# A change to a kernel

A Trainium2 kernel in raw Bass. Each change is traced through the code before it is run; then its result is given, and at the end why.

## The inputs

From the reference program:

~~~python
D_MODEL = 1024
BATCH = 1
SEQ = 256
DEPTH = 2
CHUNK = 64
N_A_LAYERS = DEPTH // 2
N_B_LAYERS = DEPTH - N_A_LAYERS
RWKV_HEAD = 64
RWKV_HEADS = D_MODEL // RWKV_HEAD
DECAY_LORA = 64
A_LORA = 64
GATE_LORA = 160
LNX_EPS = 64e-5
DA_HEAD_DIM = 64
DA_HEADS = D_MODEL // (2 * DA_HEAD_DIM)
DA_V_DIM = 2 * DA_HEAD_DIM
ROPE_DIM = DA_HEAD_DIM // 4
ROPE_THETA = 500000.0
Q_BLOCK = 128
SUBLN_EPS = 1e-5
D_FF = ((8 * D_MODEL + 3 * 256 - 1) // (3 * 256)) * 256
NORM_EPS = 1e-6
DEPTH_2 = 1
GRID_W = 64
CTX_LEN = 256
HG_DIM = 128
HG_WIDTH = D_MODEL // 2
HG_HEADS = HG_WIDTH // HG_DIM
MLP_WIDTH = D_MODEL - HG_WIDTH
MLP_HEADS = 4
MLP_DIM = MLP_WIDTH // MLP_HEADS
MLP_CHUNK = 128
SCAN_CHUNK = 32
MIX_WIDTH = HG_WIDTH + MLP_WIDTH
PROJ_WIDTH = 5 * HG_WIDTH + 2 * MLP_WIDTH
D_FF_2 = 2816
CONV_W = 3
EPS = 1e-6
_drawn_inputs = setup_inputs
def setup_inputs(seed=0):
    out = dict(first_inputs(seed))
    for name, value in second_inputs(seed + 1).items():
        if name != "x":
            out[name + "_2"] = value
    return out
def setup_inputs(seed=0):
    import zlib
    import numpy as np
    out = dict(_drawn_inputs(seed))
    spreads = {}
    factors = {'rw_w1': 3.411,
     'rw_w2': 3.428,
     'rw_lnx_w': 4.044,
     'kv_g': 3.62,
     'k_norm_g': 5.536,
     'da_q_norm_g': 5.339,
     'da_lam_q2': 3.422,
     'da_subln_g': 5.789,
     'ctx_2': 8.0,
     'c_ctx_2': 8.0,
     'b_ada_2': 3.47,
     'norm_mix_2': 2.689,
     'norm_ffn_2': 2.844,
     'hg_norm_2': 6.037,
     'sgu_norm_g_2': 4.995,
     'sgu_norm_b_2': 8.0,
     'b_spatial_2': 5.621,
     'conv_b_2': 8.0}
    for name, (base, spread) in spreads.items():
        noise = np.random.default_rng([zlib.crc32(name.encode()), seed]).standard_normal(out[name].shape)
        drawn = base * np.exp(spread * noise) if base else spread * noise
        out[name] = __import__('jax').numpy.asarray(drawn.astype(out[name].dtype))
    for name, factor in factors.items():
        out[name] = (out[name] * factor).astype(out[name].dtype)
    return out
~~~

## The kernel

This version passes the check below. Parts that the changes do not touch are left out, as marked.

~~~python
import concourse.bass as bass
from concourse import mybir
from contextlib import ExitStack
import math
import numpy as np
F32 = mybir.dt.float32
F32R = mybir.dt.float32r
I32 = mybir.dt.int32
ALU = mybir.AluOpType
ACT = mybir.ActivationFunctionType
AXX = mybir.AxisListType.X
P = 128
D = 1024
KT = D // P
S = 256
TT = S // P
CH = 64
FF = 2816
FT = FF // P
LEV = 7
SQUARE = 5
SQ = 32
# ... lines 23 to 61 left out
CONS = [("ident", P), ("ones", P), ("head_sum", P), ("right_left", LEV * P), ("left_right", LEV * P), ("score_mask", 4 * P), ("centre", P), ("later", P), ("near", P), ("joins", (SQUARE - 1) * SQ), ("rope_swap", P), ("cos", S), ("sin", S)]
# ... lines 63 to 117 left out
def build(nc, wide, down, x_t, ctx_t, cols, cons, rows, w_sp, out):
    with ExitStack() as ctx:
# ... lines 120 to 128 left out
        def sem(name):
            if name not in sems:
                sems[name] = ctx.enter_context(nc.semaphore(name))
            return sems[name]
# ... lines 133 to 163 left out
        def place(key, among=tuple(range(NBANK))):
# ... lines 165 to 199 left out
        place(("norm", 0))
        plan_proj("k")
        for i in range(4):
            place(("l1", i))
        unit_job("lora1", 0, 0, ("l1", 3))
        unit_job("lora1", 0, 1, ("l1", 3))
        for cb in range(KT):
            place(("l2", cb))
        def plan_r(p, among):
            place(("r", p), among)
            unit_job("r", p // 2, p % 2, ("r", p))
        plan_tokens("v", 0, [("v", 0), ("v", 1)])
        place(("kksum", 0))
        plan_r(0, tuple(range(NBANK)))
        plan_tokens("v", 1, [("v", 2), ("v", 3)])
        for p, pair in enumerate(PAIRS):
            nxt = p + 1 < len(PAIRS)
            for g in pair:
                for j in range(4):
                    place(("sc", g, j), SCORE_BANKS)
            if p == 0:
                for what in ("bonus", "bkt", "vt"):
                    place((what, 0), SIDE_BANKS)
            if nxt:
                plan_r(p + 1, SIDE_BANKS)
            else:
# ... lines 226 to 232 stand in the diff
                    place(("kksum", p + 1), SIDE_BANKS)
                elif l == 1:
                    for j in range(p):
                        place(("yvar", j), SIDE_BANKS)
            for what in ("q0", "sa0", "st", "q1", "sa1", "yt"):
                for g in pair:
                    place((what, g), CHAIN_BANKS)
                if what in AFTER and nxt:
                    place((AFTER[what], p + 1), SIDE_BANKS)
                if what in ("sa0", "q1") and p >= 2:
                    place(("l2g", 2 * (p - 2) + (what == "q1")), SIDE_BANKS)
        place_at(("yc", 3), 4)
        place_at(("yvar", 3), 5)
        for i in range(4):
            place_at(("o", i), (6, 7, 0, 1)[i])
            unit_job("o", i // 2, i % 2, ("o", i))
        place(("norm", 1))
        plan_ffn(0, lambda c: [("norm", 2)] if c == 10 else ())
        place(("norm", 3))
        plan_proj("ak")
        plan_proj("aq")
        for n in ("aksum", "aqsum"):
            for j in range(4):
                place((n, j))
        plan_tokens("av", 0, [("av", 0), ("av", 1)])
        for n, among in (("akrot", (0, 1, 2, 3)), ("aqrot", (6, 7, 4, 5))):
# ... lines 259 to 304 left out
        for l in range(LEV):
# ... lines 306 to 332 left out
        def bank_of(key):
            return banks[jobs[key][0]]
# ... lines 335 to 337 left out
        def wait_freed(eng, key):
            b, use = jobs[key]
            eng.wait_ge(free[b], use + 1)
# ... lines 341 to 373 left out
        HIGH_BUF = {"mix0": 10, "mix4": 8, "mix5": 11, "y": 4, "ffn0": 1, "hc": 10, "hkv": 1, "hq": 3,
                    "ao": 2, "ffn1": 1, "hx": 1, "mix": 6, "ffn2": 1}
        def value_of(name):
            return buf[LOW_BUF[name]]
        def low_of(name):
            return part[LOW_BUF[name]]
        def high_of(name):
            return part[HIGH_BUF[name]]
        def part_value(name, j):
            return 4 * SPLITS.index(name) + j + 1
        TAPS = [(i, j) for i in range(3) for j in range(3)]
        ROWS_X, GRID = S // 64, 64
        h_t, hh_t = buf[0], buf[1]
        k_t, r_t, a_t, w_t, g_t, v_tok = buf[4], buf[5], buf[6], buf[7], buf[3], buf[9]
        lora = buf[2]
        lora_wa, lora_g = buf[9], buf[8]
        kk_t, b_t = buf[0], buf[1]
        grow_p, bk_tok, cum_p = (flat(buf[2])[:, 512 * i:512 * (i + 1)] for i in (0, 2, 3))
        y_t = buf[7]
        v_tokf = v_tok[:, :, :].rearrange("p (t a) b -> p t (a b)", t=TT)
        scores = [buf[10][:, :, :].rearrange("p (j a) b -> p j (a b)", j=4),
                  buf[11][:, :, :].rearrange("p (j a) b -> p j (a b)", j=4)]
        y_sq = buf[1]
        def chain_parts(g):
            t = work[:, g % 2]
            return t[:, 0, :], t[:, 1, :], t[:, 2, :], t[:, 3, 0:P], t[:, 3, P:2 * P]
        def left_of(g):
# ... lines 401 to 406 stand in the diff
        buffers_free = {5: [("k", 3)], 4: [("l1", 0)]}
        NORM_SQ = [buf[4], buf[9], buf[9], buf[9], buf[10], buf[9], buf[10], buf[9]]
        ak_t, aq_t, ao_t = buf[4], buf[6], buf[9]
        k_sq, q_sq, ao_sq = buf[7], buf[9], buf[3]
        av_tok = buf[5][:, :, :].rearrange("p (t a) b -> p t (a b)", t=TT)
        turn_t = buf[8]
        prob = buf[7][:, :, :].rearrange("p (w i q) n -> p w i (q n)", w=2, i=2)
        Q_COLS = [slice(0, P), slice(P, 3 * P)]
        prob_t = buf[8][:, :, :].rearrange("p (w a) n -> p w (a n)", w=2)
        def act_value(f):
            return buf[2][:, f % ACTS, :]
        def act_low(f):
            return part[2][:, f % ACTS, :]
        def act_high(f):
            return part[5][:, f % ACTS, :]
        def wait_act_slot(eng, n, f):
            if f >= ACTS:
                wait_unit(eng, UNIT_NO[(f"dn{n}", (f - ACTS) // 2, 0)])
        def gate_tmp(f):
            return buf[8][:, f % 4, :]
        def grid(f):
            return buf[8][:, 4 + 2 * (f % 2):6 + 2 * (f % 2), :].rearrange("p a b -> p (a b)")[:, 0:6 * 66].rearrange("p (r c) -> p r c", c=66)
        ctx_r = buf[11]
        f_c = work[:, 0, :, :].rearrange("p (d t) n -> p d t n", d=2)
        v_c = work[:, 1, 0:2, :]
        k_c = buf[10][:, :, :].rearrange("p (d t a) n -> p d t (a n)", d=2, t=TT)
# ... lines 433 to 436 left out
        block_decay = [f_x] + [flat(buf[10])[:, 2 * D - (2 * D >> l - 1):2 * D - (2 * D >> l)].rearrange("p (h n) -> p h n", h=2 * HG) for l in range(1, LEV + 1)]
# ... lines 438 to 469 left out
        with nc.Block() as block:
            @block.sync
            def _(sp):
# ... lines 473 to 497 left out
            @block.tensor
            def _(pe):
                mm = nc.tensor.matmul
                def open_bank(key):
                    b, use = jobs[key]
                    if use > 0:
                        pe.wait_ge(free[b], use)
                    return banks[b]
                def close(ins, key):
                    ins.then_inc(full[jobs[key][0]], 1)
# ... lines 508 to 518 left out
                def tile_of(name, kt, tok=slice(0, S)):
# ... lines 520 to 522 left out
                def norm(n):
                    bank = open_bank(("norm", n))
# ... lines 525 to 528 left out
                    close(last, ("norm", n))
# ... lines 530 to 545 left out
                def project(name, x):
                    for c in range(2):
                        for j in range(2):
                            w = arrived(name, c, j)
                            bank = open_bank((name, 2 * c + j))
                            close(unit_columns(bank, w, x, c + j == 0), (name, 2 * c + j))
                def tokens(stage, i, keys, x, first, which=(0, 1)):
                    for half in which:
                        w = arrived(stage, i, half)
                        if not half:
                            for t in range(TT):
                                open_bank(keys[t])
                        both = [(k, t) for k in range(KT // 2) for t in range(TT)] if first else [(k, t) for t in range(TT) for k in range(KT // 2)]
                        for k, t in both:
# ... lines 560 to 562 left out
                            last = split_mm(bank_of(keys[t])[:, :], tile_of(x, kt, slice(t * P, (t + 1) * P)), [z[:, k, :] for z in w],
                                            kt == 0, kt == KT - 1)
                            if kt == KT - 1:
                                close(last, keys[t])
                        if not half:
                            last.then_inc(sem("unit_used"), 1)
                def sums_over(name, lhs, src, before):
                    for j in range(4):
                        before(j)
                        bank = open_bank((name, j))
                        close(mm(bank[:, :], lhs, piece(src, j), start=True, stop=True), (name, j))
                def gate_up(n, c):
                    for i in range(2):
                        w = arrived(f"gu{n}", c, i)
                        key = ("gu", n, 2 * c + i)
                        bank = open_bank(key)
                        close(unit_columns(bank, w, f"ffn{n}", c + i == 0), key)
# ... lines 580 to 585 left out
                def down_pair(n, c):
                    w = arrived(f"dn{n}", c, 0)
                    if c == 0:
                        for j in range(KT // 2):
                            open_bank(("dn", n, j))
# ... lines 591 to 595 left out
                def feed_forward(n, after_gate=lambda c: None, after_first=lambda: None):
# ... lines 597 to 602 left out
                    for cb in range(KT):
# ... lines 604 to 609 left out
                        if cb % 2:
                            close(last, ("dn", n, cb // 2))
                pe.wait_ge(sem("con_in"), 16)
                pe.wait_ge(sem("x_squares"), 1)
                bank = open_bank(("norm", 0))
                close(mm(bank[:, 0:S], const("ones"), NORM_SQ[0][:, 0, :], start=True, stop=True), ("norm", 0))
# ... lines 616 to 619 left out
                for i, (c0, m, src) in enumerate([(0, 64, 1), (64, 64, 2), (128, 128, 3), (256, 32, 3)]):
                    bank = open_bank(("l1", i))
# ... lines 622 to 625 left out
                    close(last, ("l1", i))
# ... lines 627 to 629 left out
                for cb in range(KT):
                    bank = open_bank(("l2", cb))
# ... lines 632 to 634 left out
                    close(last, ("l2", cb))
                def key_sum(p):
                    pe.wait_ge(sem("kk_sq"), p + 1)
                    bank = open_bank(("kksum", p))
                    close(mm(bank[:, :], const("head_sum"), piece(b_t, p), start=True, stop=True), ("kksum", p))
                def project_r(p):
                    w = arrived("r", p // 2, p % 2)
                    bank = open_bank(("r", p))
                    close(unit_columns(bank, w, "mix4", p == 0), ("r", p))
                def bonus_sum(p):
                    pe.wait_ge(sem("bonus_in"), p + 1)
                    bank = open_bank(("bonus", p))
                    close(mm(bank[:, :], const("head_sum"), piece(a_t, p), start=True, stop=True), ("bonus", p))
                def keys_by_token(p):
                    pe.wait_ge(sem("tilde_ready"), 4 * p + 3)
                    bank = open_bank(("bkt", p))
# ... lines 651 to 654 left out
                    close(last, ("bkt", p))
                def values_by_channel(p):
                    for t in range(TT):
                        wait_freed(pe, ("v", 2 * (p // 2) + t))
                    bank = open_bank(("vt", p))
# ... lines 660 to 663 left out
                    close(last, ("vt", p))
                def y_centre(j):
                    for g in (2 * j, 2 * j + 1):
                        wait_freed(pe, ("yt", g))
                    bank = open_bank(("yc", j))
                    close(mm(bank[:, :], const("centre"), piece(y_t, j), start=True, stop=True), ("yc", j))
                def y_variance(j):
                    pe.wait_ge(sem("y_sq"), j + 1)
                    bank = open_bank(("yvar", j))
                    close(mm(bank[:, :], const("head_sum"), piece(y_sq, j), start=True, stop=True), ("yvar", j))
                def o_tiles(i, kts):
                    w = arrived("o", i // 2, i % 2)
                    bank = bank_of(("o", i)) if kts[0] else open_bank(("o", i))
# ... lines 677 to 681 left out
                    if kts[-1] == KT - 1:
                        close(last, ("o", i))
                side = {"bonus": bonus_sum, "vt": values_by_channel, "bkt": keys_by_token}
                def gate_lora(j):
# ... lines 686 to 689 left out
                    bank = open_bank(("l2g", j))
# ... lines 691 to 694 left out
                    close(last, ("l2g", j))
# ... lines 696 to 700 left out
                for p, pair in enumerate(PAIRS):
                    nxt = p + 1 < len(PAIRS)
                    pe.wait_ge(sem("tilde_ready"), 4 * p + 4)
                    for g in pair:
                        for c in range(2):
                            for hd in range(2):
                                key = ("sc", g, 2 * c + hd)
                                bank = open_bank(key)
                                part = slice(hd * CH, hd * CH + CH)
                                tok = slice(c * P, (c + 1) * P)
                                at_, bt_, kt_, rt_ = (z[part, g, tok] for z in (kk_t, b_t, k_t, r_t))
                                mm(bank[:, 0:P], bt_, at_, start=True, stop=True)
                                mm(bank[CH:P, 0:CH], at_[:, CH:P], bt_[:, 0:CH], start=True, stop=True)
                                mm(bank[:, P:2 * P], bt_, rt_, start=True, stop=True)
                                mm(bank[:, 2 * P:3 * P], kt_, at_, start=True, stop=True)
                                close(mm(bank[:, 3 * P:4 * P], kt_, rt_, start=True, stop=True), key)
                    if p == 0:
                        bonus_sum(0)
                        keys_by_token(0)
                        values_by_channel(0)
                    if nxt:
                        project_r(p + 1)
                    else:
                        for j in range(p):
                            y_centre(j)
                    for l in range(1, LEV):
                        for g in pair:
                            near, far, xt, _, x = chain_parts(g)
                            if l <= SQUARE:
                                pe.wait_ge(sem(f"x_ready{g % 2}"), SQUARE * (g // 2) + l)
                            else:
                                wait_freed(pe, ("dx", g, SQUARE))
                            if l == SQUARE:
                                pe.wait_ge(sem(f"far_ready{g % 2}"), g // 2 + 1)
                            bank = open_bank(("y", g, l))
# ... lines 736 to 761 stand in the diff
                        if l == 1 and nxt:
                            key_sum(p + 1)
                        elif l == 1:
                            for j in range(p):
                                y_variance(j)
                    for what in ("q0", "sa0", "st", "q1", "sa1", "yt"):
                        for g in pair:
                            key = (what, g)
                            sc = scores[g % 2]
                            xt = work[:, g % 2, 2, :]
                            q0, sa0, st, q1 = (work[:, g % 2, 0, i * P:(i + 1) * P] for i in range(4))
                            sa1 = work[:, g % 2, 3, 0:P]
                            if what == "sa0":
                                wait_freed(pe, ("q0", g))
                                wait_freed(pe, ("dxt", g, LEV - 1))
                            elif what != "q0":
                                wait_freed(pe, ({"st": "sa0", "q1": "st", "sa1": "q1", "yt": "sa1"}[what], g))
                            if what == "st" and g == pair[0]:
                                wait_freed(pe, ("bkt", p))
                            if what == "q0" and g % 4 == 0:
                                for t in range(TT):
                                    wait_freed(pe, ("v", g // 2 + t))
                            bank = open_bank(key)
                            if what in ("q0", "q1"):
                                c = int(what[1])
                                if c:
                                    mm(bank[:, 0:P], kk_t[:, g, P:S], st, start=True, stop=False)
                                for hd in range(2):
                                    o = hd * CH
                                    last = mm(bank[:, o:o + CH], sc[:, 2 * c + hd, 2 * P:3 * P], v_tokf[:, c, g * P + o:g * P + o + CH],
                                              start=c == 0, stop=c == 0 or hd == 1)
                            elif what in ("sa0", "sa1"):
                                c = int(what[2])
                                for hd in range(2):
                                    o = hd * CH
                                    j = 2 * c + hd
                                    last = mm(bank[:, o:o + CH], xt[:, j * P:(j + 1) * P], (q0, q1)[c][:, o:o + CH], start=True, stop=True)
                            elif what == "st":
# ... lines 800 to 812 left out
                            close(last, key)
                        if what in AFTER and nxt:
                            side[AFTER[what]](p + 1)
                        if what in ("sa0", "q1") and p >= 2:
                            gate_lora(2 * (p - 2) + (what == "q1"))
# ... lines 818 to 839 left out
                def scores_of(h):
                    for i in range(2):
                        bank = open_bank(("s", h, i))
# ... lines 843 to 845 left out
                        close(last, ("s", h, i))
                def turn_probs(h):
                    pe.wait_ge(sem("prob_ready"), 2 * h + 2)
                    bank = open_bank(("pt", h))
                    for i in range(3):
                        last = nc.tensor.transpose(bank[:, i * P:(i + 1) * P], prob[:, h % 2, 0, i * P:(i + 1) * P], ident)
                    close(last, ("pt", h))
                def values(h):
                    wait_freed(pe, ("pt", h))
                    bank = open_bank(("ao", h))
                    t_ = prob_t[:, h % 2, :]
                    mm(bank[:, 0:S], av_tok[:, 0, h * P:(h + 1) * P], t_[:, 0:S], start=True, stop=False)
                    close(mm(bank[:, P:S], av_tok[:, 1, h * P:(h + 1) * P], t_[:, S:S + P], start=False, stop=True), ("ao", h))
                def context(pieces):
                    for d, half, t in pieces:
                        w = arrived("ctx", d, half)
                        key = ("ctx", d, t)
                        bank = bank_of(key) if half else open_bank(key)
                        for k in range(KT // 2):
                            kt = KT // 2 * half + k
                            wait_part("hc", kt)
                            last = split_mm(bank[:, :], tile_of("hc", kt, slice(t * P, (t + 1) * P)), [z[:, k, :] for z in w], kt == 0, kt == KT - 1)
                        if half:
                            close(last, key)
                        elif t == TT - 1:
                            last.then_inc(sem("unit_used"), 1)
                def sum_heads(j):
                    pe.wait_ge(sem("ao_sq"), j + 1)
                    bank = open_bank(("aosum", j))
                    close(mm(bank[:, :], const("ones"), piece(ao_sq, j), start=True, stop=True), ("aosum", j))
# ... lines 876 to 896 left out
                def context_states(c):
                    if c == 4:
                        pe.wait_ge(sem("ctx_log"), 1)
                        for d in range(2):
                            tri = const(("later", "score_mask")[d], (0, 2)[d] * P)
                            for t in range(TT):
                                bank = open_bank(("csum", d, t))
# ... lines 904 to 907 left out
                                close(last, ("csum", d, t))
                    if c == 7:
                        pe.wait_ge(sem("ctx_k"), 1)
                        for d in range(2):
                            bank = open_bank(("cstate", d))
# ... lines 913 to 916 left out
                            close(last, ("cstate", d))
                feed_forward(1, context_states)
                norm(5)
                def in_half(d, half):
# ... lines 921 to 924 left out
                    bank = open_bank(("in", d, half))
                    close(unit_columns(bank, w, "hx", d + half == 0), ("in", d, half))
                def level(l):
                    pe.wait_ge(sem("reach_ready"), l + 1)
                    for t in range(TT):
                        for dr in range(2):
                            bank = open_bank(("lv", l, dr, t))
# ... lines 932 to 934 left out
                            close(last, ("lv", l, dr, t))
                def gate_spatial():
                    pe.wait_ge(sem("vv_ready"), 1)
                    pe.wait_ge(sem("wsp_in"), 16)
                    for j in range(2):
                        bank = open_bank(("z", j))
# ... lines 941 to 945 left out
                        close(last, ("z", j))
                def mo_half(i, upper):
                    w = arrived("mo", i // 2, i % 2)
                    bank = bank_of(("mo", i)) if upper else open_bank(("mo", i))
# ... lines 950 to 954 left out
                    if upper:
                        close(last, ("mo", i))
# ... lines 957 to 960 left out
                for t in range(TT):
                    bank = open_bank(("diag", t))
                    tok = slice(t * P, (t + 1) * P)
                    for h in range(HG):
                        last = mm(bank[:, h * P:(h + 1) * P], k_sum[:, h, tok], q_x[:, h, tok], start=True, stop=True)
                    close(last, ("diag", t))
                for l in range(LEV):
# ... lines 968 to 972 left out
                pe.wait_ge(sem("reach_ready"), LEV + 1)
                for d in range(2):
                    bank = open_bank(("cross", d))
                    s_tok, t_tok = (slice(0, P), slice(P, S)) if d == 0 else (slice(P, S), slice(0, P))
                    for h in range(HG):
                        last = mm(bank[:, h * P:(h + 1) * P], reach_k[:, 4 * d + h, s_tok], reach_q[:, 4 * d + h, t_tok], start=True, stop=True)
                    close(last, ("cross", d))
# ... lines 980 to 984 left out
                for j in range(2):
                    bank = open_bank(("go", j))
# ... lines 987 to 993 left out
                    close(last, ("go", j))
                for i in range(1, MO_SPLIT):
                    mo_half(i, 0)
                for j in range(2):
                    pe.wait_ge(sem("go_sq"), j + 1)
                    bank = open_bank(("gsum", j))
                    close(mm(bank[:, :], const("ones"), o_sq[:, 2 * j:2 * j + 2, :].rearrange("p a b -> p (a b)"), start=True, stop=True),
# ... lines 1001 to 1008 left out
            @block.scalar
            def _(eng):
# ... lines 1011 to 1015 left out
                def release(ins, key):
                    ins.then_inc(free[jobs[key][0]], 1)
                def split_to(n):
                    while done[0] < min(n, len(UNITS)):
# ... lines 1020 to 1028 left out
                        raw, _, hi = unit_views(u)
                        act_(hi, raw, ACT.Copy).then_inc(sem("unit_high"), 1)
                def ahead(stage, i, half):
                    split_to(UNIT_NO[(stage, i, half)] + HIGHS + 1)
                def part_of(name, j):
                    eng.wait_ge(sem("part_raw"), part_value(name, j))
                    act_(piece(high_of(name), j), piece(value_of(name), j), ACT.Copy).then_inc(sem("part_high"), 1)
# ... lines 1036 to 1049 left out
                def proj_out(name, dst):
                    for j in range(4):
                        wait_full(eng, (name, j))
                        release(act_(piece(dst, j), bank_of((name, j))[:, :], ACT.Copy), (name, j))
                        ahead(name, j // 2, j % 2)
                def tokens_out(stage, c, keys, dst):
                    ahead(stage, c, 0)
                    for t in range(TT):
                        wait_full(eng, keys[t])
                        release(act_(dst(t), bank_of(keys[t])[:, :], ACT.Copy), keys[t])
# ... lines 1060 to 1068 left out
                def gate_high(n, f):
                    wait_freed(eng, ("gu", n, f))
                    wait_act_slot(eng, n, f)
                    act_(act_high(f), act_value(f), ACT.Copy).then_inc(sem("act_high"), 1)
# ... lines 1073 to 1111 left out
                def lora_in(i):
                    m, f = [(64, ACT.Tanh), (64, ACT.Copy), (128, ACT.Sigmoid), (32, ACT.Sigmoid)][i]
                    wait_full(eng, ("l1", i))
                    release(act_(lora[0:m, i, :], bank_of(("l1", i))[0:m, 0:S], f), ("l1", i))
                for j in range(4):
                    wait_full(eng, ("k", j))
                    release(act_(piece(k_t, j), bank_of(("k", j))[:, :], ACT.Copy), ("k", j))
# ... lines 1119 to 1125 left out
                lora_in(3)
                ahead("lora1", 0, 1)
                for cb in range(KT):
                    key = ("l2", cb)
                    wait_full(eng, key)
                    own.go(act_(w_t[:, cb, :], bank_of(key)[:, 0:S], ACT.Sigmoid, bias=pcol("w0", cb)))
                    release(act_(a_t[:, cb, :], bank_of(key)[:, S:2 * S], ACT.Sigmoid, bias=pcol("a0", cb)), key)
                def key_square(p):
                    eng.wait_ge(sem("kk_ready"), p + 1)
                    act_(piece(b_t, p), piece(kk_t, p), ACT.Square).then_inc(sem("kk_sq"), 1)
                def key_log(p):
                    wait_freed(eng, ("kksum", p))
                    own.go(act_(piece(b_t, p), piece(b_t, p), ACT.Ln))
                def key_root(p):
                    own.settle()
                    act_(piece(b_t, p), piece(b_t, p), ACT.Exp, scale=-0.5).then_inc(sem("kk_root"), 1)
                def units(g):
                    act_(squares(chain_parts(g)[2]), spread(ident, [P, 4, P]), ACT.Copy).then_inc(sem("unit_x"), 1)
                def far_blocks(g):
                    eng.wait_ge(sem("scores_in"), g + 1)
                    far = squares(chain_parts(g)[1])
                    own.go(act_(far[0:SQ, :, SQ:CH], scores[g % 2][0:SQ, :, SQ:CH], ACT.Copy))
                    act_(far[CH:CH + SQ, :, CH + SQ:P], scores[g % 2][CH:CH + SQ, :, CH + SQ:P], ACT.Copy).then_inc(sem(f"far_ready{g % 2}"), 1)
                def left_diagonal(g):
                    eng.wait_ge(sem(f"x_ready{g % 2}"), SQUARE * (g // 2) + SQUARE)
                    x = squares(chain_parts(g)[4])
                    for b in range(2):
# ... lines 1153 to 1161 stand in the diff
                    act_(send[:, 2 * p:2 * p + 2], send[:, 2 * p:2 * p + 2], ACT.Exp, scale=-DECAY_SCALE).then_inc(sem("decay_s"), 1)
                def decay_sums(p):
                    if p:
                        eng.wait_ge(sem("tilde_ready"), 4 * p)
                    act_(grow_p, cum_p, ACT.Exp, scale=-DECAY_SCALE).then_inc(sem("decay_r"), 1)
                    eng.wait_ge(sem("decay_r"), p + 1)
                    act_(cum_p, cum_p, ACT.Exp, scale=DECAY_SCALE).then_inc(sem("decay_bk"), 1)
                def side_out(what, p, dst):
                    key = (what, p)
                    wait_full(eng, key)
                    release(act_(dst, bank_of(key)[:, :], ACT.Copy), key)
                def y_square(j):
                    key = ("yc", j)
                    wait_full(eng, key)
                    act_(piece(y_sq, j), bank_of(key)[:, :], ACT.Square).then_inc(sem("y_sq"), 1)
                    release(act_(piece(y_t, j), bank_of(key)[:, :], ACT.Copy), key)
                def y_log(j):
                    key = ("yvar", j)
                    wait_full(eng, key)
                    release(act_(piece(y_sq, j), bank_of(key)[:, :], ACT.Ln, scale=1.0 / CH, bias=eps_lnx), key)
                def y_root(j):
                    wait_freed(eng, ("yvar", j))
                    act_(piece(y_sq, j), piece(y_sq, j), ACT.Exp, scale=-0.5).then_inc(sem("y_root"), 1)
                key_square(0)
                tokens_out("v", 0, [("v", 0), ("v", 1)], lambda t: v_tokf[:, t, 0:512])
                key_log(0)
                key_root(0)
                decay_now(0)
                decay_sums(0)
                side_out("r", 0, piece(r_t, 0))
                ahead("r", 0, 0)
                tokens_out("v", 1, [("v", 2), ("v", 3)], lambda t: v_tokf[:, t, 512:1024])
                for p, pair in enumerate(PAIRS):
                    nxt = p + 1 < len(PAIRS)
                    if p == 0:
                        for g in pair:
                            units(g)
                        side_out("bonus", 0, piece(a_t, 0))
                        side_out("bkt", 0, bk_tok)
                    if nxt:
                        side_out("r", p + 1, piece(r_t, p + 1))
                        key_square(p + 1)
                    else:
                        for j in range(p):
                            y_square(j)
                        log_table()
                    for l in range(1, LEV):
                        for g in pair:
# ... lines 1210 to 1216 stand in the diff
                            for g in pair:
                                far_blocks(g)
                        if l == SQUARE:
                            for g in pair:
                                left_diagonal(g)
                            own.settle()
                            for g in pair:
                                left_corner(g)
                        if nxt:
                            if l == 1:
                                ahead("r", (p + 1) // 2, (p + 1) % 2)
                            elif l == 2:
                                key_log(p + 1)
                            elif l == 3:
                                key_root(p + 1)
                            elif l == 4:
                                decay_now(p + 1)
                            elif l == 5:
                                decay_sums(p + 1)
                        elif l <= 3:
                            y_log(l - 1)
                        else:
                            y_root(l - 4)
                    for what in ("q0", "sa0", "q1", "sa1", "yt"):
                        for g in pair:
                            key = (what, g)
                            wait_full(eng, key)
                            if what == "yt":
                                dst, src = y_t[:, g, :], bank_of(key)[:, 0:S]
                            else:
                                i = {"q0": 0, "sa0": 1, "q1": 3}.get(what)
                                dst = work[:, g % 2, 3, 0:P] if i is None else work[:, g % 2, 0, i * P:(i + 1) * P]
                                src = bank_of(key)[:, 0:P]
                            release(act_(dst, src, ACT.Copy), key)
                        if what == "sa0" and nxt:
                            side_out("bonus", p + 1, piece(a_t, p + 1))
                        if what == "sa1" and nxt:
                            for g in PAIRS[p + 1]:
                                units(g)
                        if not nxt and what in ("sa0", "sa1"):
                            part_of("y", what == "sa1")
                    if nxt:
                        for g in pair:
# ... lines 1260 to 1299 left out
                for name, dst, sq in (("ak", ak_t, k_sq), ("aq", aq_t, q_sq)):
                    for j in range(5):
                        if j < 4:
                            wait_full(eng, (name, j))
                            release(act_(piece(dst, j), bank_of((name, j))[:, :], ACT.Copy), (name, j))
# ... lines 1305 to 1320 left out
                def move_pt(h):
                    wait_full(eng, ("pt", h))
                    release(act_(prob_t[:, h % 2, 0:3 * P], bank_of(("pt", h))[:, 0:3 * P], ACT.Copy), ("pt", h))
# ... lines 1324 to 1334 left out
                def context_out(pieces):
                    for d, half, t in pieces:
                        if half:
                            key = ("ctx", d, t)
                            wait_full(eng, key)
                            release(act_(v_c[:, t, :] if d == 2 else f_c[:, d, t, :], bank_of(key)[:, :], ACT.Copy), key)
# ... lines 1341 to 1365 left out
                def context_gates(c):
# ... lines 1367 to 1381 left out
                    if c == 7:
                        for d in range(2):
                            wait_full(eng, ("cstate", d))
                            release(act_(state[:, d, :], bank_of(("cstate", d))[:, :], ACT.Copy), ("cstate", d))
# ... lines 1386 to 1402 left out
                for l in range(LEV + 1):
# ... lines 1404 to 1409 left out
                    elif d == 5 and half:
                        for t in range(TT):
                            wait_full(eng, ("in", d, t))
                            release(act_(v_x[:, t, :], bank_of(("in", d, t))[:, :], ACT.Copy), ("in", d, t))
# ... lines 1414 to 1423 left out
                    if l == LEV - 1:
                        part_of("mix", 0)
                        part_of("mix", 1)
                for j in range(2):
                    key = ("go", j)
                    wait_full(eng, key)
                    release(act_(o_t[:, 2 * j:2 * j + 2, :].rearrange("p a b -> p (a b)"), bank_of(key)[:, :], ACT.Copy), key)
# ... lines 1431 to 1443 left out
                for f in range(FT):
# ... lines 1445 to 1448 left out
                    act_(grid(f)[:, 1:5, 1:65], bank_of(key)[:, S:2 * S].rearrange("p (r c) -> p r c", c=64), ACT.Copy).then_inc(sem("grid_in"), 1)
# ... lines 1450 to 1465 left out
            @block.gpsimd
            def _(pool):
# ... lines 1468 to 1516 left out
            @block.vector
            def _(eng):
# ... lines 1519 to 1521 left out
                def release(ins, key):
                    ins.then_inc(free[jobs[key][0]], 1)
# ... lines 1524 to 1584 left out
                def ffn(n, gname, between=lambda c: None):
                    norm_root((1, 4)[n])
                    norm_apply(resid, f"ffn{n}", lambda kt: pcol(gname, kt))
                    for f in range(FT):
                        ahead(f"gu{n}", f // 2, f % 2)
                        gated(n, f, slice(S, 2 * S))
# ... lines 1591 to 1610 left out
                def shifted(j):
                    two = slice(2 * j, 2 * j + 2)
# ... lines 1613 to 1679 left out
                def decay_ends(p):
                    own.settle()
                    two = slice(2 * p, 2 * p + 2)
# ... lines 1683 to 1698 left out
                def bonus_terms(p):
                    wait_freed(eng, ("r", p))
                    own.settle()
                    for kt in of_pair(p):
                        ins = v.scalar_tensor_tensor(a_t[:, kt, :], r_t[:, kt, :], pcol("r_k", kt), k_t[:, kt, :], ALU.mult, ALU.mult)
# ... lines 1704 to 1755 left out
                for p, pair in enumerate(PAIRS):
                    nxt = p + 1 < len(PAIRS)
                    for g in pair:
# ... lines 1759 to 1761 left out
                            if g >= 2:
                                wait_full(eng, ("yt", g - 2))
                            release(v.tensor_tensor(scores[g % 2][:, j, :], bank_of(key)[:, :], const("score_mask", 0, 512), ALU.mult), key)
                    def turned(g, back):
                        xt, x = squares(chain_parts(g)[2]), squares(chain_parts(g)[4])
                        for b in range(4):
                            r = slice(b * SQ, (b + 1) * SQ)
                            dst, src = (xt[r, :, r], x[r, :, :])[::-1 if back else 1]
                            ins = v.transpose(dst, src)
                            own.go(ins) if b < 3 else ins.then_inc(sem(f"{'x' if back else 'xt'}_ready{g % 2}"), 1)
                    for g in pair:
                        near, _, xt, _, _ = chain_parts(g)
                        eng.wait_ge(sem("unit_x"), g + 1)
                        for j in range(4):
                            wait_freed(eng, ("sc", g, j))
                        eng.sem_inc(sem("scores_in"), 1)
                        v.copy_predicated(squares(xt), spread(const("left_right"), [P, 4, P]).bitcast(I32), scores[g % 2][:, :, 0:P])\
                            .then_inc(sem(f"xt_ready{g % 2}"), 1)
                        own.go(v.tensor_tensor(squares(near), scores[g % 2][:, :, 0:P], spread(const("near"), [P, 4, P]), ALU.mult))
                        eng.wait_ge(sem(f"xt_ready{g % 2}"), SQUARE * (g // 2) + 1)
                        own.settle()
                        turned(g, True)
                    if nxt:
                        keys_raw(p + 1)
                    for l in range(1, LEV):
                        for g in pair:
                            if l < SQUARE:
# ... lines 1789 to 1795 stand in the diff
                                turned(g, False)
# ... lines 1797 to 1805 stand in the diff
                                key = ("dxt", g, l)
                                wait_full(eng, key)
                                wait_freed(eng, ("dx", g, SQUARE))
                                release(v.tensor_copy(work[0:CH, g % 2, 2, :].rearrange("p (j n) -> p j n", j=4)[:, :, CH:P],
                                                      bank_of(key)[0:CH, 0:4 * CH].rearrange("p (j n) -> p j n", j=4)), key)
                        if l == 1 and p == 0:
                            bonus_out(0)
                        if nxt:
                            if l == 1:
                                decay_scan(p + 1)
                            elif l == 2:
                                key_floor(p + 1)
                                decay_centre(p + 1)
                            elif l == 3:
                                decay_ends(p + 1)
                            elif l == 4:
                                keys_unit(p + 1)
                            elif l == 5:
                                keys_scaled(p + 1)
                                bonus_terms(p + 1)
                            else:
                                tilde_first(p + 1)
                                tilde_rest(p + 1)
                    if not nxt:
                        y_out(0)
                    eng.wait_ge(sem("decay_s"), p + 1)
                    for g in pair:
# ... lines 1833 to 2028 left out
                for d in (1, 2):
# ... lines 2030 to 2033 left out
                    four = slice(4 * d - 4, 4 * d)
                    ins = v.scalar_tensor_tensor(reach_q[:, four, :], q_x, HG_SCALE, f_x[:, four, :], ALU.mult, ALU.mult)
# ... lines 2036 to 2040 left out
                def reach_on(l, both=True):
                    b = 1 << l
                    own.settle()
                    for d in range(2):
                        decay = block_decay[l][:, 4 * d:4 * d + 4, :].rearrange("p h (n r) -> p (h n) r", r=2)
                        n = decay.shape[1]
                        near, far = (0, 1) if d == 0 else (1, 0)
                        q_far = halves(reach_q, d, b)[far]
                        k_near = halves(reach_k, d, b)[near]
                        own.go(v.tensor_tensor(q_far, q_far, decay[:, :, near:near + 1].to_broadcast([P, n, b]), ALU.mult))
                        if both:
                            own.go(v.tensor_tensor(k_near, k_near, decay[:, :, far:far + 1].to_broadcast([P, n, b]), ALU.mult))
# ... lines 2053 to 2095 left out
                def spatial_out():
                    for j in range(2):
                        key = ("z", j)
                        wait_full(eng, key)
                        for i in range(2):
                            h = 2 * j + i
                            dst = mix_t[:, h, :].rearrange("p (t n) -> p t n", t=TT)
                            ins = v.tensor_tensor(dst, bank_of(key)[:, i * S:(i + 1) * S].rearrange("p (t n) -> p t n", t=TT),
# ... lines 2104 to 2109 left out
                for l in range(LEV):
# ... lines 2111 to 2116 left out
                    if l + 2 <= LEV:
# ... lines 2118 to 2128 left out
                reach_on(LEV, False)
# ... lines 2130 to 2149 left out
                for j in range(4):
                    key = ("mo", j)
                    wait_full(eng, key)
                    for i in range(2):
                        kt = 2 * j + i
                        ins = v.scalar_tensor_tensor(resid[:, kt, :], bank_of(key)[:, i * S:(i + 1) * S], ada[:, 16 + kt, 0:1], resid[:, kt, :],
# ... lines 2156 to 2164 left out
                for f in range(FT):
# ... lines 2166 to 2169 left out
                    for n, (i, j) in enumerate(TAPS):
# ... lines 2171 to 2173 left out
                        ins = v.scalar_tensor_tensor(acc, view, pcol("conv_w", 9 * f + n), acc, ALU.mult, ALU.add)
                        own.step(ins) if n < 8 else ins.then_inc(sem("conv_done"), 1)
                    if f >= 1:
                        gated(2, f - 1, slice(0, S))
                    if f % 2 and f // 2 >= LAG:
                        ahead("dn2", f // 2 - LAG, 0)
                gated(2, FT - 1, slice(0, S))
# ... lines 2181 to 2186 left out
def constants():
# ... lines 2188 to 2190 left out
    lv = [((i >> (l + 1)) == (j >> (l + 1))) & ((i >> l) & 1 == 1) & ((j >> l) & 1 == 0) for l in range(LEV)]
# ... lines 2192 to 2195 left out
    z["near"] = (i < j) & (i // SQ == j // SQ)
    z["joins"] = np.concatenate([np.take_along_axis(m, i // SQ * SQ + np.arange(SQ)[None, :], 1) for m in lv[1:SQUARE]], 1)
# ... lines 2198 to 2213 left out
    return np.ascontiguousarray(np.concatenate([np.asarray(z[n], np.float32) for n, _ in CONS], 1))
# ... lines 2215 to 2232 left out
def layout(x):
# ... lines 2234 to 2258 left out
    made = {"wide": np.concatenate(wide, 0), "down": np.concatenate(down, 0), "x_t": tr(g["x"]), "ctx_t": tr(g["ctx_2"]),
            "cols": np.concatenate([cols[n] for n, _ in COLS], 1), "cons": constants(), "rows": rows.reshape(1, NROW),
# ... lines 2261 to 2273 left out
~~~

## The check

Each version is built for the chip and then run in the instruction-level simulator with its race detector on. The run must end, and the outputs must be finite and agree with the reference within bounds. A version can fail by a data race, a semaphore race, a deadlock, NaN or inf, wrong values, a read of memory that it has not written, or a refusal by the build. The simulator fills memory that was never written with NaN and refuses most reads of bytes that still belong to an earlier tile. The race detector takes semaphore waits and drains, with what follows from them, as order. Queue order serves between TensorE's matmuls and transposes, except in the row-tile case below; on another engine it does not order a compute instruction's write after an earlier compute instruction's read, whatever the distance. It also counts as data races, when nothing orders them, two engines on one PSUM bank and 32-partition quadrant, reads included; two matmuls from different row tiles of one tiling mode into one bank and quadrant; and two Pool instructions in which different Q7 cores both read or both write the same 16 partitions, the cores being counted from each operand's start partition. A wait on an engine's compute instruction covers its earlier compute instructions. Most reads of SBUF or PSUM bytes last written under another tensor's name are refused, padding included.

## Change 1, to the kernel above

~~~diff
--- before.py
+++ after.py
@@ -226,7 +226,7 @@
                 for j in range(p):
                     place(("yc", j), SIDE_BANKS)
             for l in range(1, LEV):
-                for what in ("y", "dx") if l < LEV - 1 else ("y", "dxt"):
+                for what in ("y", "dx") if l < SQUARE else ("y", "corner", "dx") if l < LEV - 1 else ("y", "dxt"):
                     for g in pair:
                         place((what, g, l), CHAIN_BANKS)
                 if l == 1 and nxt:
@@ -401,6 +401,10 @@
             return work[0:CH, g % 2, 3, 2 * P:4 * P].rearrange("p (j n) -> p j n", j=4)
         def wide_y(g):
             return work[0:CH, g % 2, 3, 0:4 * CH]
+        def own_cols(j):
+            return slice(j * (P - SQ), j * (P - SQ) + P)
+        def own_squares(t):
+            return t.rearrange("p (j n) -> p j n", j=4)[:, :, 0:SQ]
         def squares(t):
             return t.rearrange("p (j n) -> p j n", j=4)
         mix_of = [2, 1, 4, 5, 0, 3]
@@ -736,26 +740,29 @@
                             for j in range(4):
                                 s_ = slice(j * P, (j + 1) * P)
                                 if l < LEV - 1:
-                                    last = mm(bank[:, j * SQ:(j + 1) * SQ], (near if l < SQUARE else far)[:, s_], x[:, j * SQ:(j + 1) * SQ], start=True, stop=True)
+                                    last = mm(bank[:, own_cols(j)], (near if l < SQUARE else far)[:, s_], x, start=True, stop=True)
                                 else:
                                     last = mm(bank[0:CH, j * CH:(j + 1) * CH], scores[g % 2][CH:P, j, 0:CH], xt[CH:P, j * P + CH:(j + 1) * P], start=True, stop=True)
                             close(last, ("y", g, l))
                         for g in pair:
                             _, _, xt, y, _ = chain_parts(g)
                             wait_freed(pe, ("y", g, l))
-                            what = "dx" if l < LEV - 1 else "dxt"
-                            bank = open_bank((what, g, l))
                             if l <= SQUARE:
                                 pe.wait_ge(sem(f"xt_ready{g % 2}"), SQUARE * (g // 2) + l)
                             else:
-                                pe.wait_ge(sem(f"x_left{g % 2}"), g // 2 + 1)
+                                wait_freed(pe, ("corner", g, SQUARE))
+                            if l == SQUARE:
+                                bank = open_bank(("corner", g, l))
+                                for j in range(4):
+                                    last = mm(bank[0:CH, own_cols(j)], xt[:, j * P:j * P + CH], y, start=True, stop=True)
+                                close(last, ("corner", g, l))
+                            what = "dx" if l < LEV - 1 else "dxt"
+                            bank = open_bank((what, g, l))
                             for j in range(4):
-                                y_ = y[:, j * SQ:(j + 1) * SQ]
                                 if l < SQUARE:
-                                    last = mm(bank[:, j * SQ:(j + 1) * SQ], xt[:, j * P:(j + 1) * P], y_, start=True, stop=True)
+                                    last = mm(bank[:, own_cols(j)], xt[:, j * P:(j + 1) * P], y, start=True, stop=True)
                                 elif what == "dx":
-                                    mm(bank[0:CH, (4 + j) * SQ:(5 + j) * SQ], xt[:, j * P:j * P + CH], y_, start=True, stop=True)
-                                    last = mm(bank[0:P - SQ, j * SQ:(j + 1) * SQ], xt[:, j * P + SQ:(j + 1) * P], y_, start=True, stop=True)
+                                    last = mm(bank[0:P - SQ, own_cols(j)], xt[:, j * P + SQ:(j + 1) * P], y, start=True, stop=True)
                                 else:
                                     last = mm(bank[0:CH, j * CH:(j + 1) * CH], left_of(g)[:, j, :], wide_y(g)[:, j * CH:(j + 1) * CH], start=True, stop=True)
                             close(last, (what, g, l))
@@ -1153,9 +1160,9 @@
                         r = slice(b * SQ, (b + 1) * SQ)
                         own.go(act_(left_of(g)[r, :, r], x[r, :, :], ACT.Copy))
                 def left_corner(g):
-                    key = ("dx", g, SQUARE)
+                    key = ("corner", g, SQUARE)
                     wait_full(eng, key)
-                    act_(left_of(g)[SQ:CH, :, 0:SQ], bank_of(key)[SQ:CH, P:2 * P].rearrange("p (j n) -> p j n", j=4), ACT.Copy).then_inc(sem(f"x_left{g % 2}"), 1)
+                    release(act_(left_of(g)[SQ:CH, :, 0:SQ], own_squares(bank_of(key)[SQ:CH, :]), ACT.Copy), key)
                 def decay_now(p):
                     eng.wait_ge(sem("cum_ready"), p + 1)
                     act_(piece(w_t, p), piece(w_t, p), ACT.Exp, scale=-DECAY_SCALE).then_inc(sem("decay_a"), 1)
@@ -1210,7 +1217,7 @@
                             key = ("y", g, l)
                             wait_full(eng, key)
                             if l < LEV - 1:
-                                release(act_(chain_parts(g)[3], bank_of(key)[:, 0:P], ACT.Copy), key)
+                                release(act_(squares(chain_parts(g)[3]), own_squares(bank_of(key)[:, :]), ACT.Copy), key)
                             else:
                                 release(act_(wide_y(g), bank_of(key)[0:CH, 0:4 * CH], ACT.Copy), key)
                         if l == 1:
@@ -1789,7 +1796,7 @@
                                 key = ("dx", g, l)
                                 wait_full(eng, key)
                                 x = squares(chain_parts(g)[4])
-                                block = bank_of(key)[:, 0:P].rearrange("p (j n) -> p j n", j=4)
+                                block = own_squares(bank_of(key)[:, :])
                                 v.copy_predicated(x, spread(const("joins", (l - 1) * SQ, SQ), [P, 4, SQ]).bitcast(I32), block).then_inc(sem(f"x_ready{g % 2}"), 1)
                                 eng.wait_ge(sem(f"x_ready{g % 2}"), SQUARE * (g // 2) + l + 1)
                                 eng.sem_inc(free[jobs[key][0]], 1)
@@ -1797,9 +1804,8 @@
                             elif l == SQUARE:
                                 key = ("dx", g, l)
                                 wait_full(eng, key)
-                                eng.wait_ge(sem(f"x_left{g % 2}"), g // 2 + 1)
                                 xt = squares(chain_parts(g)[2])
-                                block = bank_of(key)[:, 0:P].rearrange("p (j n) -> p j n", j=4)
+                                block = own_squares(bank_of(key)[:, :])
                                 own.go(v.transpose(xt[0:SQ, :, SQ:CH], block[0:SQ]))
                                 release(v.transpose(xt[CH:CH + SQ, :, CH + SQ:P], block[CH:CH + SQ]), key)
                             else:
~~~

### Trace

1. The hunks in order.
 - Plan: level 5 (`SQUARE`) now places `y`, `corner`, `dx` in CHAIN_BANKS; levels 1–4 keep `y`, `dx`; level 6 keeps `y`, `dxt`.
 - Helpers: `own_cols(j)` is a 128-wide window starting at 96j; `own_squares` takes the first 32 of each 128 columns.
 - PE: `y`, `dx` and `corner` now stream all 128 columns of `x` or `y`. `corner` gets its own bank, and the wait on `x_left` becomes `wait_freed(corner)`.
 - ACT `left_corner`: reads the corner bank and releases it; `x_left` goes.
 - ACT `y` evacuation: strided source into `squares(y)`.
 - DVE, levels 1–4: strided `block` for `copy_predicated`.
 - DVE, level 5: strided `block`, and the `x_left` wait is removed.

2. Plan branches. `LEV = 7`, `SQUARE = 5`. At l=1 and l=4, `l < SQUARE` gives y, dx. At l=5, `l < LEV - 1` gives y, corner, dx. At l=6 it gives y, dxt. PE opens `("corner", g, l)` only under `if l == SQUARE`, and ACT looks up `("corner", g, SQUARE)`. Every opened key is planned, and every planned key is opened.

3. Column arithmetic. The windows are 0:128, 96:224, 192:320 and 288:416, all inside the 512 fp32 columns of a bank. Square j sits at 32j inside the moving operand, so it lands at 96j + 32j = 128j: 0, 128, 256, 384. `own_squares` reads 128j : 128j+32. These agree.

4. Does a later window spoil an earlier wanted square? Matmul 1 writes 96:224, and square 0 occupies 0:32. Matmul 2 writes 192:320, and square 1 occupies 128:160. Matmul 3 writes 288:416, and square 2 occupies 256:288, ending exactly where matmul 3 begins. The overlaps 96:128, 192:224 and 288:320 hold only unwanted products. For these overlaps every matmul has `start=True`. The Trainium skill (PSUM) states that such a matmul clears the bits, not the data, and overwrites its own output. The earlier wanted data therefore survives. It also states that matmuls write PSUM in issue order, so the overlapping writes are ordered. No sum is spoilt.

5. Are the extra streamed columns written? `x` is filled by `turned(g, True)`, whose four steps write `x[r, :, :]` for all rows and all four squares; `x_ready` counts the last. `y` is written whole by `act_(squares(chain_parts(g)[3]), own_squares(bank_of(key)[:, :]), ACT.Copy)`: 128 rows, 4×32. PE waits `wait_freed(pe, ("y", g, l))` before reading it. The cross products multiply a block of one score by the squares of another, all data already written; nothing reads them. No NaN enters by this route.

6. Level 5 shapes. `corner` uses `xt[:, j*P:j*P+CH]`, 128×64, and writes rows 0:64. `dx` uses 96 columns and writes 0:96. ACT reads rows 32:64 into `left_of(g)[SQ:CH, :, 0:SQ]`, both [32, 4, 32]. DVE transposes rows 0:32 and 64:96, each [32, 4, 32] in and out. Is a strided transpose input new? `turned(g, True)` already transposes from `xt[r, :, r]`, with stride 128. PSUM as the single tensor input of a VectorE instruction is allowed, and the fp32 reads are element aligned. The `copy_predicated` shapes are [128, 4, 32] throughout. Operands are legal on these lines.

7. Bank order. Placement is c0, c1, d0, d1 for the pair; PE issues c0, d0, c1, d1. Can the inversion hang? Only if c1 and d0 share a bank: d0 would then wait for a release of c1, which PE has not issued. The body of `place` and the size of CHAIN_BANKS are left out. In a rotation over two banks A, B: y0 A, y1 B, c0 A, c1 B, d0 A, d1 B. PE runs c0 on A, d0 on A after c0 is freed, c1 on B, d1 on B. Over three: y0 A, y1 B, c0 C, c1 A, d0 B, d1 C, and each bank's uses are met in order. Over four: c0 C, c1 D, d0 A, d1 B, also in order. Consecutive placements coincide only with a single bank or an uneven chooser. The printed lines show neither; this stays a residual risk.

8. In the two-bank case d0 waits for ACT to free c0. Does ACT wait on d0? ACT at l=5 evacuates y0 and y1, runs `left_diagonal` for both, settles, then runs `left_corner`. `left_diagonal` waits `x_ready >= 5*(g//2)+5`. The increments per g are one from `turned(g, True)` and four from l=1..4, five in all; PE's own `y` at l=5 has already waited for five. `left_corner` needs only c0 full. No cycle; then c1 and d1 follow in the same way.

9. Removed `x_left` wait on DVE: what did it guard? It held back the release of a bank that ACT was also reading. Now ACT reads only the corner bank and DVE only the dx bank, each released by its sole reader. `own.go` covers the first transpose; the release is on the second, and the check counts a wait on a compute instruction as covering its earlier compute instructions.
 The DVE writes `xt[0:SQ, :, SQ:CH]`, which the corner matmul also reads. DVE waits `dx` full, and for each g PE issues corner before dx. PE matmuls complete in program order, so the corner read is finished. This closes.

10. PE at l=6. `wait_freed(pe, ("corner", g, SQUARE))` waits for the ACT release, on the last write of `left_of(g)`. The earlier `left_diagonal` copies are on the same engine, and so covered. `wait_freed` of `y` at l=6 covers `wide_y`. Can a foreign increment satisfy the corner wait? `free[b]` must reach use+1, and each later use of the bank opens only after the preceding release, so the count rises in use order.

11. `wide_y` at l=6 overwrites both `y` and `x`. ACT waits y(g,6) full; that PE work comes after corner and dx of g, which read `y`, and after y(g,5), which read `x`. ACT's own `left_diagonal` reads of `x` are followed by `own.settle()`. For the next pair, DVE's write of `x` follows `unit_x`, incremented by ACT after those reads.

12. PSUM sharing. Each bank passes PE → reader → release → PE by `full` and `free`. All new matmuls contract over 128 partitions, so no differing row tiles appear. `x_left` has no printed user left.

13. Weighing. Arithmetic, data order and operand legality close. The riskiest new access is the corner's read of `xt` and `y` beside the DVE transpose; DVE's `wait_full` on `dx`, issued after corner on PE, closes it. The remaining doubt is a deadlock from the inverted placement order, possible only if the unseen chooser puts c1 and d0 on one bank. The forecast is a pass.

Verdict before the run: it passes the check (chance of passing: 80 in 100).

### Result

The version passed the check. It also gave the right result on a Trainium2 chip.

## Why change 1 passed

A near version failed with a data race:

~~~text
RaceCondition: Single-core race (core 0)
WRITE(work_68) without proper synchronization with prior op READ(work_68) which is PE instruction #565, but this WRITE is only synchronized with PE instructions through #560.
Prior Instruction I-1148 :  PE Matmult wait:S[bank_free0]>=9 out=[dt.float32@bank0_set:[[512, 64], [1, 128]]] in=[dt.float32@work_68_set+1536:[[4096, 128], [1, 128]], dt.float32@work_68_set+1024:[[4096, 128], [1, 64]]] start_tensor_calc=True stop_tensor_calc=True tile_size=(128, 64) tile_position=(0, 0) 
[cut]
~~~

From that version to this one:

~~~diff
--- before.py
+++ after.py
@@ -227,5 +227,5 @@
                     place(("yc", j), SIDE_BANKS)
             for l in range(1, LEV):
-                for what in ("y", "dx") if l < SQUARE else ("y", "dx", "corner") if l < LEV - 1 else ("y", "dxt"):
+                for what in ("y", "dx") if l < SQUARE else ("y", "corner", "dx") if l < LEV - 1 else ("y", "dxt"):
                     for g in pair:
                         place((what, g, l), CHAIN_BANKS)
@@ -748,10 +748,15 @@
                             _, _, xt, y, _ = chain_parts(g)
                             wait_freed(pe, ("y", g, l))
-                            what = "dx" if l < LEV - 1 else "dxt"
-                            bank = open_bank((what, g, l))
                             if l <= SQUARE:
                                 pe.wait_ge(sem(f"xt_ready{g % 2}"), SQUARE * (g // 2) + l)
                             else:
                                 wait_freed(pe, ("corner", g, SQUARE))
+                            if l == SQUARE:
+                                bank = open_bank(("corner", g, l))
+                                for j in range(4):
+                                    last = mm(bank[0:CH, own_cols(j)], xt[:, j * P:j * P + CH], y, start=True, stop=True)
+                                close(last, ("corner", g, l))
+                            what = "dx" if l < LEV - 1 else "dxt"
+                            bank = open_bank((what, g, l))
                             for j in range(4):
                                 if l < SQUARE:
@@ -762,11 +767,4 @@
                                     last = mm(bank[0:CH, j * CH:(j + 1) * CH], left_of(g)[:, j, :], wide_y(g)[:, j * CH:(j + 1) * CH], start=True, stop=True)
                             close(last, (what, g, l))
-                        if l == SQUARE:
-                            for g in pair:
-                                _, _, xt, y, _ = chain_parts(g)
-                                bank = open_bank(("corner", g, l))
-                                for j in range(4):
-                                    last = mm(bank[0:CH, own_cols(j)], xt[:, j * P:j * P + CH], y, start=True, stop=True)
-                                close(last, ("corner", g, l))
                         if l == 1 and nxt:
                             key_sum(p + 1)
~~~

The easiest place to break is level 5, where the corner matmuls read `xt[:, j * P:j * P + CH]` while VectorE writes `v.transpose(xt[0:SQ, :, SQ:CH], block[0:SQ])` into the same `xt`. The change drops VectorE's `x_left` wait, so only `wait_full(eng, key)` on `("dx", g, l)` orders that write. It is enough because PE now issues `close(last, ("corner", g, l))` before it opens and closes `dx` for the same g. The check's rule is that a wait on an engine's compute instruction covers its earlier compute instructions, and the Trainium skill (PSUM) states that matmuls complete in program order.

The near version issued the corner matmuls in a second loop, after both `dx` groups. A full `dx` then covered nothing of the corner. Its message shows this: a write of `work_68` was ordered only through PE #560, while PE #565, a 128-by-64 matmul reading `work_68`, was still a reader. The 64-wide operand and the offset of 512 elements between the operands fit `xt` and `y` of a corner matmul. The writer is not named; it is likely the VectorE transpose.

The trace in hindsight. The forecast was right. Step 9 decided it: "for each g PE issues corner before dx", which is what the near version lacks.
Step 7 left a doubt about the placement order c0, c1, d0, d1 against the issue order c0, d0, c1, d1; it rested on the left-out body of `place` and on CHAIN_BANKS. The run settles it for this plan: no deadlock. The chip result agrees. Step 4's overlapping `start=True` windows are settled too: the values are right in the simulator and on the chip.

To carry over. When a change gives a matmul group its own bank and drops another engine's wait, check that the wait left on that engine covers every matmul that reads the bytes it overwrites, as a wait on the last of them or on a later matmul does.
